# A change to a kernel

A Trainium2 kernel in Tile. Each change is traced through the code before it is run; then its result is given, and at the end why.

## The inputs

From the reference program:

~~~python
D_MODEL = 1024
BATCH = 1
SEQ = 2048
DEPTH = 2
PLE_DIM = 256
RET_HEADS = 4
RET_HEAD_DIM = 128
SB_HEADS = 4
SB_HEAD_DIM = 128
RET_WIDTH = RET_HEADS * RET_HEAD_DIM
SB_WIDTH = SB_HEADS * SB_HEAD_DIM
EVEN_WIDTH = RET_WIDTH + SB_WIDTH
EVEN_PROJ = 4 * RET_WIDTH + 4 * SB_WIDTH
RET_CHUNK = 128
SB_BLOCK = 128
ROPE_BASE = 10000.0
RWKV_HEAD_DIM = 64
RWKV_HEADS = D_MODEL // RWKV_HEAD_DIM
DECAY_LORA = 64
ICLR_LORA = 64
VRES_LORA = 32
N_EVEN = (DEPTH + 1) // 2
N_ODD = DEPTH // 2
N_VRES = max(N_ODD - 1, 0)
RMS_EPS = 1e-6
GN_EPS = 1e-5
LNX_EPS = 64e-5
kernel_name = "hybrid_retention_stickbreak_rwkv7_ple"
_drawn_inputs = setup_inputs
def setup_inputs(seed: int = 0) -> dict:
    key = jax.random.key(seed)
    ks = jax.random.split(key, 32)
    nrm = lambda kk, shape, s: jax.random.normal(kk, shape, jnp.float32) * s
    uni = lambda kk, shape: jax.random.uniform(kk, shape, jnp.float32)
    D = D_MODEL
    return {
        "x": nrm(ks[0], (BATCH, SEQ, D), 1.0),
        "p": nrm(ks[1], (DEPTH, BATCH, SEQ, PLE_DIM), 1.0),
        "norm_gain": 1.0 + nrm(ks[2], (DEPTH, D), 0.1),
        "final_gain": 1.0 + nrm(ks[3], (D,), 0.1),
        "ple_proj": nrm(ks[4], (DEPTH, PLE_DIM, D), PLE_DIM ** -0.5),
        "ple_gate": nrm(ks[5], (DEPTH, D, D), D ** -0.5),
        "even_w_in": nrm(ks[6], (N_EVEN, D, EVEN_PROJ), D ** -0.5),
        "even_w_out": nrm(ks[7], (N_EVEN, EVEN_WIDTH, D), EVEN_WIDTH ** -0.5),
        "ret_gn_gain": 1.0 + nrm(ks[8], (N_EVEN, RET_WIDTH), 0.1),
        "odd_mu": uni(ks[9], (N_ODD, 6, D)),
        "odd_w_in": nrm(ks[10], (N_ODD, 4, D, D), D ** -0.5),
        "odd_w_out": nrm(ks[11], (N_ODD, D, D), D ** -0.5),
        "rwkv_w0": -6.0 + 5.0 * uni(ks[12], (N_ODD, D)),
        "rwkv_w1": nrm(ks[13], (N_ODD, D, DECAY_LORA), D ** -0.5),
        "rwkv_w2": nrm(ks[14], (N_ODD, DECAY_LORA, D), 0.1 * DECAY_LORA ** -0.5),
        "rwkv_a0": nrm(ks[15], (N_ODD, D), 0.1),
        "rwkv_a1": nrm(ks[16], (N_ODD, D, ICLR_LORA), D ** -0.5),
        "rwkv_a2": nrm(ks[17], (N_ODD, ICLR_LORA, D), 0.1 * ICLR_LORA ** -0.5),
        "rwkv_v0": 1.0 + nrm(ks[18], (N_VRES, D), 0.1),
        "rwkv_v1": nrm(ks[19], (N_VRES, D, VRES_LORA), D ** -0.5),
        "rwkv_v2": nrm(ks[20], (N_VRES, VRES_LORA, D), 0.1 * VRES_LORA ** -0.5),
        "rwkv_k_k": 0.85 + nrm(ks[21], (N_ODD, D), 0.1),
        "rwkv_k_a": 1.0 + nrm(ks[22], (N_ODD, D), 0.1),
        "rwkv_r_k": nrm(ks[23], (N_ODD, RWKV_HEADS, RWKV_HEAD_DIM), 0.1),
        "rwkv_lnx_gain": 1.0 + nrm(ks[24], (N_ODD, D), 0.1),
        "rwkv_lnx_bias": nrm(ks[25], (N_ODD, D), 0.02),
    }
def setup_inputs(seed=0):
    import zlib
    import numpy as np
    out = dict(_drawn_inputs(seed))
    spreads = {}
    factors = {'rwkv_w1': 8.0,
     'rwkv_w2': 8.0,
     'rwkv_a0': 3.966,
     'rwkv_a1': 3.974,
     'rwkv_a2': 4.009,
     'rwkv_lnx_bias': 8.0}
    for name, (base, spread) in spreads.items():
        noise = np.random.default_rng([zlib.crc32(name.encode()), seed]).standard_normal(out[name].shape)
        drawn = base * np.exp(spread * noise) if base else spread * noise
        out[name] = __import__('jax').numpy.asarray(drawn.astype(out[name].dtype))
    for name, factor in factors.items():
        out[name] = (out[name] * factor).astype(out[name].dtype)
    return out
~~~

## The kernel

This version passes the check below. Parts that the changes do not touch are left out, as marked.

~~~python
import math
from contextlib import ExitStack
import numpy as np
import concourse.bass as bass
import concourse.tile as tile
from concourse import mybir
F32 = mybir.dt.float32
F32R = mybir.dt.float32r
AF = mybir.ActivationFunctionType
ALU = mybir.AluOpType
PSUM = bass.MemoryType.PSUM
DRAM = bass.MemoryType.DRAM
P = 128
D = 1024
S = 2048
NB = D // P
HT = 1024
NHALF = S // HT
TB = 512
NTB = HT // TB
NTT = HT // P
RH = 4
SH = 4
NH = 16
C = 64
# ... lines 26 to 45 left out
def constants():
    p = np.arange(P)
    c = np.zeros((P, C_N), np.float32)
    c[:, C_ID : C_ID + P] = np.eye(P)
    c[:, C_RET : C_RET + P] = p[:, None] <= p[None, :]
    c[:, C_SB : C_SB + P] = np.where(p[None, :] < p[:, None], 0.0, NEG)
    s, t = (p % C)[:, None], np.arange(C)[None, :]
    c[:, C_ST : C_ST + C] = s < t
    c[:, C_IN : C_IN + C] = s <= t
    c[:, C_OFF : C_OFF + C] = s // 32 < t // 32
    c[:, C_SEL] = p < 64
    c[:, C_SEL + 1] = p >= 64
    g = 1.0 - 2.0 ** (-5.0 - np.arange(RH))
    c[:, C_QS : C_QS + RH] = g[None, :] ** (p - (P - 1.0))[:, None]
    c[:, C_KS : C_KS + RH] = QK * g[None, :] ** (P - 1.0 - p)[:, None]
    c[:, C_SCAN : C_SCAN + TB] = (np.arange(TB) % C != 0)[None, :]
    inv = (10000.0 ** (-np.arange(64) / 64)).astype(np.float32)
    ang = (np.arange(S, dtype=np.float32)[:, None] * inv[None, :]).astype(np.float64)
# ... lines 64 to 71 stand in the diff
        for it in list(live):
            for _ in range(it[1]):
                try:
                    next(it[0])
                except StopIteration:
                    live.remove(it)
                    break
class Trunk:
    def __init__(self, ctx, tc, ins, out):
        self.ctx, self.tc, self.nc, self.i, self.out = ctx, tc, tc.nc, ins, out
        nc = self.nc
        pool = lambda name, bufs, **kw: ctx.enter_context(tc.tile_pool(name=name, bufs=bufs, **kw))
        self.cst = pool("cst", 1)
        self.dr = pool("dr", 1, space=DRAM)
        self.n = 0
        k = self.cst.tile([P, C_N], F32, name="k")
        nc.sync.dma_start(k, ins["c_mat"])
        self.k = k
        self.ident = k[:, C_ID : C_ID + P]
        self.identr = self.cst.tile([P, P], F32R, name="identr")
        nc.scalar.copy(self.identr, self.ident)
        self.sbmask = self.cst.tile([P, P], F32R, name="sbmask")
        nc.scalar.copy(self.sbmask, k[:, C_SB : C_SB + P])
        self.ones = self.cst.tile([P, 1], F32, name="ones")
        nc.gpsimd.memset(self.ones, 1.0)
# ... lines 97 to 99 left out
        self.ssacc = self.cst.tile([P, HT], F32, name="ssacc")
        self.gstate = self.cst.tile([P, RH, P], F32, name="gstate")
# ... lines 102 to 104 left out
        self.pc = self.cst.tile([P, NB, HT // C], F32, name="pc")
        self.dd = {}
    def open_dense(self, es):
        pool = lambda name, bufs: es.enter_context(self.tc.tile_pool(name=name, bufs=bufs))
        self.wraw, self.wp, self.act = pool("wraw", 2), pool("wp", 5), pool("act", 16)
    def u(self, s):
        self.n += 1
        return f"{s}_{self.n}"
    def load_vectors(self):
        nc, i = self.nc, self.i
        rows = [
# ... lines 116 to 126 left out
        with self.tc.tile_pool(name="vl", bufs=1) as vl, self.tc.tile_pool(name="vps", bufs=1, space=PSUM) as vps:
            t = vl.tile([n, P], F32, name="vrows")
            nc.gpsimd.memset(t, 0.0)
            for j, src in rows:
                nc.sync.dma_start(t[j * NB : (j + 1) * NB, :], src.rearrange("(b p) -> b p", p=P))
            nc.sync.dma_start(t[V_GN * NB : V_GN * NB + RH, :], i["ret_gn_gain"][0].rearrange("(b p) -> b p", p=P))
            ps = vps.tile([P, n], F32, name="vt")
            nc.tensor.transpose(ps, t, self.ident[:n, :n])
# ... lines 135 to 137 left out
        nc.vector.tensor_scalar(self.omu, v[:, V_MU * NB : (V_MU + 6) * NB], -1.0, 1.0, op0=ALU.mult, op1=ALU.add)
        self.oka = self.cst.tile([P, NB], F32, name="oka")
        nc.vector.tensor_scalar(self.oka, v[:, V_KA * NB : (V_KA + 1) * NB], -1.0, 1.0, op0=ALU.mult, op1=ALU.add)
    def col(self, which, b):
        return self.vec[:, which * NB + b : which * NB + b + 1]
    def split(self, src, hi, lo, lo_eng=None):
        nc = self.nc
        nc.scalar.copy(hi, src)
        (lo_eng or nc.vector).tensor_tensor(lo, src, hi.bitcast(F32), op=ALU.subtract)
    def weights(self, src, shape):
        nc = self.nc
        raw = self.wraw.tile(shape, F32, tag="wraw", name=self.u("wraw"))
        for dst, s in src(raw):
            nc.sync.dma_start(dst, s)
        hi = self.wp.tile(shape, F32R, tag="whi", name=self.u("whi"))
        lo = self.wp.tile(shape, F32R, tag="wlo", name=self.u("wlo"))
        self.split(raw, hi, lo, nc.gpsimd)
# ... lines 155 to 164 left out
    def mm3(self, ps, a, b, first, last):
        nc = self.nc
        nc.tensor.matmul(ps, a[0], b[0], start=first, stop=False)
        nc.tensor.matmul(ps, a[0], b[1], start=False, stop=False)
        nc.tensor.matmul(ps, a[1], b[0], start=False, stop=last)
    def proj_T(self, w, acts, evac, psp, nb=NB, m=P):
        pss = [psp.tile([P, TB], F32, tag="proj", name=self.u("pj")) for _ in range(NTB)]
# ... lines 172 to 187 left out
            pss = [psp.tile([P, TB], F32, tag="proj", name=self.u("pj")) for _ in range(2)]
# ... lines 189 to 210 left out
        nc.vector.tensor_scalar(v, src, scale, eps, op0=ALU.mult, op1=ALU.add)
# ... lines 212 to 218 left out
    def l0_norm(self, w):
# ... lines 220 to 222 left out
        with tc.tile_pool(name="n0", bufs=2) as sb, tc.tile_pool(name="n0p", bufs=2, space=PSUM) as psp:
            for tb in range(NTB):
                xs = []
                rbp = psp.tile([P, TB], F32, tag="rb", name=self.u("rbp"))
                for j in range(4):
# ... lines 228 to 231 left out
                    st = sb.tile([P, 1], F32, tag="st", name=self.u("st"), bufs=4)
# ... lines 233 to 255 left out
    def retention(self, w):
        nc, tc = self.nc, self.tc
        wi = self.i["even_w_in"][0]
        with ExitStack() as es:
            pool = lambda n, b, **kw: es.enter_context(tc.tile_pool(name=n, bufs=b, **kw))
            sb = pool("rt", 2)
            pj = pool("rtj", 4, space=PSUM)
            pq = pool("rtq", 2, space=PSUM)
            po = pool("rto", 2, space=PSUM)
            rope = sb.tile([P, NTT, 192], F32, name=self.u("rope"), tag="rope", bufs=1)
            nc.sync.dma_start(rope, self.i["c_rope"][w * HT : (w + 1) * HT, :].rearrange("(t p) c -> p t c", p=P))
            def load(h):
                res = []
                for b0 in range(0, NB, 2):
                    res.append(
# ... lines 271 to 284 left out
            def head(h, ws):
                on = sb.tile([P, NTT, P], F32, tag="on", name=self.u("on"))
                sg = sb.tile([P, NTT, P], F32, tag="sg", name=self.u("sg"))
                st = sb.tile([P, NTT, 6], F32, tag="bst", name=self.u("bst"))
                mv = sb.tile([P, NTT, 2], F32, tag="mv", name=self.u("mv"))
                gc = (1.0 - 2.0 ** (-5.0 - h)) ** P
                def tok(t, ps):
                    qk = sb.tile([P, 2, 2, 64], F32, tag="qk", name=self.u("qk"))
                    nc.scalar.activation(qk[:, 0], ps[:, 0:128], AF.Copy, scale=self.k[:, C_QS + h : C_QS + h + 1])
                    nc.scalar.activation(qk[:, 1], ps[:, 128:256], AF.Copy, scale=self.k[:, C_KS + h : C_KS + h + 1])
# ... lines 295 to 299 left out
                    cosb = rope[:, t, 0:64].unsqueeze(1).unsqueeze(1).to_broadcast([P, 2, 2, 64])
                    sinb = rope[:, t, 64:192].rearrange("p (h f) -> p h f", h=2).unsqueeze(1).to_broadcast([P, 2, 2, 64])
                    nc.vector.tensor_tensor(ra, qk, cosb, op=ALU.mult)
                    nc.gpsimd.tensor_tensor(rb, qk[:, :, ::-1, :], sinb, op=ALU.mult)
                    nc.vector.tensor_tensor(ra, ra, rb, op=ALU.add)
# ... lines 305 to 308 left out
                    tp = pq.tile([P, 4, P], F32, tag="tp", name=self.u("tp"))
                    nc.tensor.transpose(tp[:, 0], rf[:, 0:128], self.ident)
                    nc.tensor.transpose(tp[:, 1], rf[:, 128:256], self.ident)
                    qkT = sb.tile([P, 2, P], F32, tag="qkT", name=self.u("qkT"))
                    nc.scalar.copy(qkT, tp[:, 0:2])
                    yield
                    nc.tensor.matmul(tp[:, 2], qkT[:, 1], qkT[:, 0], start=True, stop=True)
                    sT = sb.tile([P, P], F32, tag="sT", name=self.u("sT"))
                    nc.vector.tensor_tensor(sT, tp[:, 2], self.k[:, C_RET : C_RET + P], op=ALU.mult)
                    yield
                    ob = po.tile([P, 2, P], F32, tag="ob", name=self.u("ob"))
# ... lines 320 to 322 left out
                    nc.vector.scalar_tensor_tensor(self.gstate[:, h], ob[:, 1], gc, tst, op0=ALU.mult, op1=ALU.add)
                    nc.vector.bn_stats(st[:, t], ob[:, 0])
                    nc.vector.bn_aggr(mv[:, t], st[:, t])
                    nc.scalar.copy(on[:, t], ob[:, 0])
                    yield
                queue = []
                for _ in self.proj_N(ws, self.hn, lambda t, ps: queue.append(tok(t, ps)), pj):
# ... lines 330 to 335 left out
                rs = self.rsqrt(sb, mv[:, :, 1], 1.0, GN_EPS, NTT, "rs")
                mx = self.dr.tile([P, HT], F32, name=self.u("mx"))
                self.mixed[h] = mx
                yield
                for q in range(2):
                    tp = pq.tile([P, 4, P], F32, tag="tp", name=self.u("tq"))
                    for j in range(4):
# ... lines 343 to 347 left out
                        nc.tensor.transpose(tp[:, j], on[:, t], self.ident)
                        yield
                    mo = sb.tile([P, TB], F32, tag="mo", name=self.u("mo"))
                    nc.scalar.activation(mo, tp.rearrange("p a b -> p (a b)"), AF.Copy, scale=self.col(V_GN, h))
                    nc.sync.dma_start(mx[:, q * TB : (q + 1) * TB], mo)
                    yield
            yield from chain(lambda h=h: head(h, load(h)) for h in range(RH))
    def stick(self, w):
        nc, tc, dd = self.nc, self.tc, self.dd
        wi = self.i["even_w_in"][0]
# ... lines 358 to 367 stand in the diff
                def evac(t, ps):
                    vt = sb.tile([P, 2, 512], F32R, tag="pst", name=self.u("vt"))
                    self.split(ps, vt[:, 0], vt[:, 1])
                    for j in range(2):
                        nc.sync.dma_start(dd["v", w][j, :, t], vt[:, j].bitcast(F32))
                yield from self.proj_N(ws, self.hn, evac, pj)
            def proj(h):
                for nm, c0 in (("k", 2560), ("q", 2048), ("g", 3584)):
                    wt = self.w_cols(wi, c0 + h * P)
                    dd[nm, h, w] = self.dr.tile([1 if nm == "g" else 2, P, HT], F32, name=self.u("d" + nm))
                    def evac(t, ps):
                        dst = dd[nm, h, w]
                        sl = slice(t * TB, (t + 1) * TB)
                        st = sb.tile([P, 2, TB], F32R, tag="pst", name=self.u("pst"))
                        hi, lo = st[:, 0], st[:, 1]
                        if nm == "k":
                            self.split(ps, hi, lo)
                        elif nm == "q":
                            nc.scalar.activation(hi, ps, AF.Copy, scale=QK)
                            nc.vector.scalar_tensor_tensor(
                                lo, ps, QK, hi.bitcast(F32), op0=ALU.mult, op1=ALU.subtract
                            )
                        else:
                            nc.scalar.copy(hi.bitcast(F32), ps)
# ... lines 392 to 497 stand in the diff
        with ExitStack() as es:
            pool = lambda n, b, **kw: es.enter_context(tc.tile_pool(name=n, bufs=b, **kw))
            hp = pool("tlh", 16)
            sb = pool("tl", 2)
            pj = pool("tlj", 4, space=PSUM)
            pp = pool("tlp", 2, space=PSUM)
            pt = pool("tlt", 2, space=PSUM)
            wt = self.w_cols(w_out, 0)
            mx = self.new_acts()
            for d in range(NB):
                for t in range(NTB):
                    sl = slice(t * TB, (t + 1) * TB)
                    m = sb.tile([P, TB], F32, tag="m", name=self.u("m"))
                    nc.sync.dma_start(m, mixed(d, sl))
                    if gates(d, sl) is not None:
# ... lines 513 to 516 left out
                    self.split(m, mx[d][0][:, sl], mx[d][1][:, sl], nc.gpsimd)
            hs = [tuple(hp.tile([P, HT], F32R, tag="hp", name=self.u("hp")) for _ in range(2)) for _ in range(NB)]
            for ob in range(NB):
                def evac(t, ps):
                    sl = slice(t * TB, (t + 1) * TB)
                    r = sb.tile([P, TB], F32, tag="r", name=self.u("r"))
                    nc.sync.dma_start(r, resid[ob][:, sl])
                    nc.vector.tensor_tensor(r, ps, r, op=ALU.add)
                    self.split(r, hs[ob][0][:, sl], hs[ob][1][:, sl], nc.gpsimd)
                nwt = self.w_cols(w_out, (ob + 1) * P) if ob + 1 < NB else None
                for _ in self.proj_T(wt, mx, evac, pj):
                    pass
                wt = nwt
            pT = self.new_acts(2)
            for q in range(NTB):
                tps = [pt.tile([P, 4, P], F32, tag="pt", name=self.u("pt")) for _ in range(2)]
                for j in range(4):
                    r0 = w * HT + (q * 4 + j) * P
                    pr = sb.tile([P, PLE], F32, tag="m", name=self.u("pr"))
                    nc.sync.dma_start(pr, i["p"][l, 0, r0 : r0 + P, :])
                    for d in range(2):
                        nc.tensor.transpose(tps[d][:, j], pr[:, d * P : (d + 1) * P], self.ident)
                sl = slice(q * TB, (q + 1) * TB)
                for d in range(2):
                    self.split(tps[d].rearrange("p a b -> p (a b)"), pT[d][0][:, sl], pT[d][1][:, sl])
            h1 = []
            for ob in range(NB):
                wg = self.w_cols(i["ple_gate"][l], ob * P)
                wq = self.w_cols(i["ple_proj"][l], ob * P, nb=2)
                if l == 0:
                    h1.append(self.dr.tile([P, HT], F32, name=self.u("h1")))
                else:
                    h1.append(self.act.tile([P, HT], F32, tag="act", name=self.u("h2")))
                def evac(t, ps):
                    sl = slice(t * TB, (t + 1) * TB)
                    g = sb.tile([P, TB], F32, tag="g", name=self.u("g"))
                    nc.scalar.activation(g, ps, AF.Sigmoid)
                    q = pp.tile([P, TB], F32, tag="pp", name=self.u("pp"))
                    for d in range(2):
                        self.mm3(
# ... lines 557 to 560 left out
                    nc.gpsimd.tensor_tensor(
                        o, hs[ob][0][:, sl].bitcast(F32), hs[ob][1][:, sl].bitcast(F32), op=ALU.add
                    )
                    nc.vector.tensor_tensor(o, o, g, op=ALU.add)
                    if ob == 0:
                        nc.scalar.activation(self.ssacc[:, sl], o, AF.Square)
                    else:
                        nc.scalar.activation(g, o, AF.Square)
                        nc.gpsimd.tensor_tensor(self.ssacc[:, sl], self.ssacc[:, sl], g, op=ALU.add)
                    if l == 0:
                        nc.sync.dma_start(h1[ob][:, sl], o)
                    else:
                        nc.scalar.activation(h1[ob][:, sl], o, AF.Copy, scale=self.col(V_GF, ob))
                for _ in self.proj_T(wg, hs, evac, pj):
                    pass
            if l == 0:
                return h1
            rs = self.token_rstd(sb, pt)
            for t in range(NTT):
                o = [sb.tile([P, TB], F32, tag="o", name=self.u("fo")) for _ in range(2)]
                for q in range(2):
                    tp = pt.tile([P, 4, P], F32, tag="pt", name=self.u("ft"))
                    for j in range(4):
                        nc.tensor.transpose(tp[:, j], h1[q * 4 + j][:, t * P : (t + 1) * P], self.ident)
# ... lines 585 to 591 left out
        ps = psp.tile([P, NTT], F32, tag="pt", name=self.u("ssp"))
# ... lines 593 to 595 left out
    def l1_proj(self, w, h1):
        nc, tc, i = self.nc, self.tc, self.i
        wi = i["odd_w_in"][0]
        dr = lambda shp, nm: self.dr.tile(shp, F32, name=self.u(nm))
# ... lines 600 to 606 left out
        with ExitStack() as es:
# ... lines 608 to 611 left out
            pj = pool("pjj", 4, space=PSUM)
# ... lines 613 to 617 left out
                rbp = pj.tile([P, TB], F32, tag="proj", name=self.u("rbp"))
# ... lines 619 to 641 left out
            def mix(p):
                xs = []
                for d in range(NB):
# ... lines 645 to 647 left out
                    for t in range(NTB):
                        a = sb.tile([P, TB], F32, tag="mxa", name=self.u("mxa"), bufs=2)
                        sl = slice(t * TB, (t + 1) * TB)
                        nc.scalar.activation(
# ... lines 652 to 654 left out
                            scale=self.omu[:, p * NB + d : p * NB + d + 1],
# ... lines 656 to 668 left out
            def run(p, evacs, xs):
                wt = self.w_cols(wi[p], 0)
                for ob in range(NB):
                    nwt = self.w_cols(wi[p], (ob + 1) * P) if ob + 1 < NB else None
                    yield from self.proj_T(wt, xs, evacs(ob), pj)
                    wt = nwt
# ... lines 675 to 677 left out
            ssp = pst.tile([P, NTT, NH], F32, tag="pt", name=self.u("ssk"))
# ... lines 679 to 707 left out
            pm = [pj.tile([P, TB], F32, tag="proj", name=self.u("pm")) for _ in range(NTB)]
# ... lines 709 to 747 left out
            bnp = pst.tile([P, NTT, 2, NB], F32, tag="pt", name=self.u("bnp"))
            def prep():
# ... lines 750 to 755 left out
                for ob in range(NB):
                    for t in range(NTB):
                        sl = slice(t * TB, (t + 1) * TB)
                        T = lambda tag, **kw: sb.tile([P, TB], F32, tag=tag, name=self.u(tag), **kw)
                        cs = lambda x: x.rearrange("p (c t) -> p c t", t=C)
# ... lines 761 to 786 left out
                        for j in range(4):
                            nc.tensor.matmul(
                                rnp[:, j * P : (j + 1) * P],
                                rnx[:, j].rearrange("p a b -> p (a b)"),
                                self.ident,
# ... lines 792 to 796 left out
                        nc.vector.tensor_tensor_scan(
                            L, self.k[:, C_SCAN : C_SCAN + TB], sg, 0.0, op0=ALU.mult, op1=ALU.add
# ... lines 799 to 801 left out
                        nc.scalar.activation(pw[:, :, 1 : C + 1], cs(L), AF.Exp, scale=-DEC)
                        nc.gpsimd.tensor_copy(self.pc[:, ob, t * NC : (t + 1) * NC], pw[:, :, C])
                        en = T("sg")
                        nc.scalar.activation(en, L, AF.Exp, scale=DEC)
                        yield
                        kp = T("kp")
                        nc.vector.tensor_scalar(
                            kp, a, self.col(V_KA, ob), self.oka[:, ob : ob + 1], op0=ALU.mult, op1=ALU.add
                        )
                        nc.gpsimd.tensor_tensor(kp, kp, k, op=ALU.mult)
                        nc.vector.scalar_tensor_tensor(k, k, self.col(V_KK, ob), rnp, op0=ALU.mult, op1=ALU.mult)
                        rk = T("L")
                        nc.vector.scalar_tensor_tensor(rk, kp, self.col(V_RK, ob), r, op0=ALU.mult, op1=ALU.mult)
# ... lines 815 to 825 left out
                        nc.vector.tensor_tensor(ar[:, :, 0], cs(k), pw[:, :, 0:C], op=ALU.mult)
                        nc.gpsimd.tensor_tensor(ar[:, :, 1], cs(r), pw[:, :, 1 : C + 1], op=ALU.mult)
                        nc.vector.tensor_tensor(a, a, k, op=ALU.mult)
                        for par in range(2):
                            hs = slice(64 * par, 64 * par + 64)
                            nc.vector.tensor_tensor(kb[hs, :, par], cs(a)[hs], cs(en)[hs], op=ALU.mult)
                            nc.gpsimd.tensor_tensor(kb[hs, :, 1 - par], cs(kp)[hs], cs(en)[hs], op=ALU.mult)
# ... lines 833 to 835 left out
            def dense():
                yield from v_proj()
                yield from g_proj()
            interleave((dense(), 2), (prep(), 1))
            bon = sb.tile([P, NTT, 2, NB], F32, tag="a", name=self.u("bon"))
            nc.scalar.copy(bon, bnp)
# ... lines 842 to 844 left out
    def recur(self, w, es, lean=False):
        nc, tc, i = self.nc, self.tc, self.i
        yT = self.dr.tile([P, NB, HT], F32, name=self.u("yT"))
        pool = lambda n, b, **kw: es.enter_context(tc.tile_pool(name=n, bufs=b, **kw))
        one = pool("rc1", 1)
        sb = pool("rc", 2)
        pg = pool("rcg", 1 if lean else 2, space=PSUM)
        pt = pool("rct", 1 if lean else 3, space=PSUM)
        px = pool("rcx", 1 if lean else 2, space=PSUM)
        py = pool("rcy", 1, space=PSUM)
        dr = pool("rcd", 2, space=DRAM)
        ahead = 3 if lean else 4
        m_st, m_off = self.k[:, C_ST : C_ST + P], self.k[:, C_OFF : C_OFF + C]
        half = lambda par: slice(64 * par, 64 * par + 64)
        NCH = HT // C
        st = [{} for _ in range(NCH)]
        T = lambda tag, shape, bufs: sb.tile(shape, F32, tag=tag, name=self.u(tag), bufs=bufs)
        lnx = []
        for nm in ("rwkv_lnx_gain", "rwkv_lnx_bias"):
            t = one.tile([P, NB, C], F32, name=self.u("lnx"))
            for par in range(2):
                src = i[nm][0].rearrange("(o s c) -> s o c", s=2, c=C)[par]
                nc.sync.dma_start(t[half(par)], src.unsqueeze(0).to_broadcast([C, NB, C]))
            lnx.append(t)
        bonus = one.tile([P, NCH, NB], F32, name=self.u("bon"))
        for par in range(2):
            nc.sync.dma_start(bonus[half(par)], self.d_b[par].rearrange("(c t) o -> t c o", t=C))
# ... lines 872 to 879 stand in the diff
            for par in range(2):
                nc.sync.dma_start(d["xr"][half(par), par], self.d_ar[half(par), :, s])
            d["kb"] = T("kb", [P, NB, 2, C], ahead - 1)
            nc.sync.dma_start(d["kb"], self.d_kb[:, :, s])
        def load_v(s):
            d = st[s]
            d["w"] = T("w", [P, 2, 2, NB, C], 2)
            for par in range(2):
# ... lines 888 to 890 left out
        def gram(s):
            d = st[s]
# ... lines 893 to 896 left out
            else:
                d["na"] = st[s - 1]["na"]
            na = d["na"]
            for g in range(2):
                obs = slice(4 * g, 4 * g + 4)
                for par in range(2):
# ... lines 903 to 908 left out
                    bc = lambda m: m.unsqueeze(1).to_broadcast([64, 4, m.shape[1]])
# ... lines 910 to 912 left out
                    nc.scalar.activation(na[br, obs, c], ps[br, :, 0:C], AF.Copy, scale=-1.0)
# ... lines 914 to 916 left out
            nc.gpsimd.tensor_tensor(
                d["aoff"], na[:, :, c], m_off.unsqueeze(1).to_broadcast([P, NB, C]), op=ALU.mult
            )
            yield
        def base(p):
            na = st[2 * p]["na"].rearrange("p o c t -> p (o c) t")
            nad = dr.tile([4, 16, 32, 32], F32, tag="nad", name=self.u("nad"))
            for b in range(4):
                o = (b % 2) * 32
                nc.sync.dma_start(nad[b].rearrange("u r t -> r u t"), na[b * 32 : (b + 1) * 32, :, o : o + 32])
# ... lines 927 to 941 stand in the diff
                            wb[:, j, m + 1 :], nb[:, m, m + 1 :], wb[:, j, m : m + 1], wb[:, j, m + 1 :],
                            op0=ALU.mult, op1=ALU.add,
                        )
                else:
                    nc.vector.tensor_tensor(
                        pr[:, :k, :n],
                        nb[:, m, m + 1 :].unsqueeze(1).to_broadcast([P, k, n]),
                        wb[:, :k, m : m + 1].to_broadcast([P, k, n]),
                        op=ALU.mult,
                    )
# ... lines 952 to 958 stand in the diff
                nc.sync.dma_start(by_q[q], wb[q::2])
            tdiag = tds[p % 2].rearrange("p o c t -> p (o c) t")
            for b in range(4):
                o = (b % 2) * 32
                nc.sync.dma_start(
                    tdiag[b * 32 : (b + 1) * 32, :, o : o + 32],
                    td[b * 16 : (b + 1) * 16].rearrange("u r t -> r u t"),
                )
            yield "scatter"
        def heads(ps, lhs, rhs):
# ... lines 969 to 973 left out
        def kbt(s):
            d = st[s]
            d["kbt"] = T("kbt", [P, NB, P], 2)
            for g in range(2):
                ps = pt.tile([P, 4, P], F32, tag="t", name=self.u("kt"))
                for j in range(4):
                    nc.tensor.transpose(ps[:, j], d["kb"][:, 4 * g + j].rearrange("p a b -> p (a b)"), self.ident)
                nc.scalar.copy(d["kbt"][:, 4 * g : 4 * g + 4], ps)
                yield
        def chunk(s):
            d = st[s]
# ... lines 985 to 994 left out
            nc.scalar.copy(xs, ps)
            yield
            ps = pt.tile([P, NB, C], F32, tag="t", name=self.u("f"))
            heads(ps, d["aoff"], t32)
            f = T("f", [P, NB, C], 1)
            nc.scalar.copy(f, ps)
            yield
            ps = pt.tile([P, NB, C], F32, tag="t", name=self.u("tt"))
            heads(ps, f, tdiag)
            tt = T("tt", [P, NB, C], 1)
            nc.vector.tensor_tensor(tt, ps, tdiag, op=ALU.add)
# ... lines 1006 to 1009 left out
            heads(ps, tt, xs)
            for par in range(2):
                nc.scalar.activation(uv[half(par), par], ps[half(par)], AF.Copy, scale=-1.0)
# ... lines 1013 to 1021 left out
            for par in range(2):
                hs = half(par)
                nx = self.sstate if s == NCH - 1 else st[s + 1]["w"][:, 0, par]
                nc.vector.tensor_tensor(tmp[hs], ps[hs], sv[hs, par], op=ALU.add)
                (nc.gpsimd if par else nc.vector).tensor_tensor(
                    nx[hs], tmp[hs], self.pc[hs, :, s].unsqueeze(2).to_broadcast([64, NB, C]), op=ALU.mult
# ... lines 1028 to 1038 left out
            nc.scalar.copy(y, ps)
            vt = d["vt"] = T("vt", [P, NB, C], 2)
            for par in range(2):
                nc.sync.dma_start(
                    vt[half(par)].rearrange("t o f -> t (o f)"), self.d_v[par, s * C : (s + 1) * C, :]
                )
            yield
        def post(s):
            d = st[s]
            y, vt = d["y"], d["vt"]
            bc = lambda x: x.unsqueeze(2).to_broadcast([P, NB, C])
            mean, var = T("mean", [P, NB], 2), T("var", [P, NB], 2)
            sq = T("sq", [P, NB, C], 1)
            nc.vector.tensor_reduce(mean, y, axis=mybir.AxisListType.X, op=ALU.add)
# ... lines 1053 to 1056 left out
            nc.vector.tensor_reduce(var, sq, axis=mybir.AxisListType.X, op=ALU.add)
# ... lines 1058 to 1060 left out
            nc.gpsimd.tensor_tensor(vt, vt, bc(bonus[:, s]), op=ALU.mult)
            nc.gpsimd.tensor_tensor(y, y, lnx[0], op=ALU.mult)
            nc.vector.tensor_tensor(vt, vt, lnx[1], op=ALU.add)
            yield
            nc.vector.tensor_tensor(y, y, vt, op=ALU.add)
            yield
            ps = pt.tile([P, 4, P], F32, tag="t", name=self.u("yt"))
            for j in range(4):
                nc.tensor.transpose(ps[:, j], y[:, 2 * j : 2 * j + 2].rearrange("p a b -> p (a b)"), self.ident)
            if s % 2 == 0:
                d["yo"] = T("yo", [P, 4, 2, 2, C], 1)
            else:
                d["yo"] = st[s - 1]["yo"]
            nc.scalar.copy(d["yo"][:, :, :, s % 2], ps.rearrange("p a (s t) -> p a s t", s=2))
            if s % 2:
                ts = slice((s - 1) * C, (s + 1) * C)
                for o2 in range(2):
                    for par in range(2):
                        nc.sync.dma_start(
                            yT[half(par), o2::2, ts],
# ... lines 1081 to 1083 left out
        def main():
            load_v(0)
            w0 = st[0]["w"]
# ... lines 1087 to 1090 left out
            for s in range(3):
                yield from gram(s)
# ... lines 1093 to 1095 left out
                if s == 0:
                    yield from kbt(s)
            yield from b
            b, ps_ = None, None
            for s in range(NCH):
# ... lines 1101 to 1119 left out
                yield from go("qbggbpqbgbqbpgbqgbkbpkqbpbqbpb")
                for n in "gkpq":
                    if n in gens:
                        for _ in gens[n]:
                            yield
                if s % 2 == 0:
                    b = base(s // 2 + 1) if s + 2 < NCH else None
                    if b:
                        yield next(b)
                elif "b" in gens:
                    for _ in gens["b"]:
                        yield
                    b = None
# ... lines 1133 to 1146 stand in the diff
                    lambda d, sl: self.mixed[d][:, sl],
# ... lines 1148 to 1160 stand in the diff
        try:
            next(queue[0])
        except StopIteration:
            queue.pop(0)
def pipeline(gens, n, depth):
    live = []
    for g in gens:
        for _ in range(n):
            next(g)
            yield
        live.append(g)
        if len(live) > depth:
            for _ in live.pop(0):
                yield
    for g in live:
        for _ in g:
            yield
# ... lines 1178 to 1196 left out
    "odd_mu", "odd_w_in", "odd_w_out", "rwkv_w0", "rwkv_w1", "rwkv_w2", "rwkv_a0", "rwkv_a1", "rwkv_a2",
    "rwkv_k_k", "rwkv_k_a", "rwkv_r_k", "rwkv_lnx_gain", "rwkv_lnx_bias",
]
def build(tc, ins, out):
    with ExitStack() as ctx:
        Trunk(ctx, tc, ins, out).run()
def kernel(**inputs):
    import concourse.bacc as bacc
    from concourse.bass_utils import run_bass_kernel_spmd
# ... lines 1206 to 1212 stand in the diff
        ins[name] = nc.dram_tensor(f"in_{name}", a.shape, mybir.dt.from_np(a.dtype), kind="ExternalInput").ap()
    out = nc.dram_tensor("out_0", (1, S, D), F32, kind="ExternalOutput").ap()
    with tile.TileContext(nc) as tc:
        build(tc, ins, out)
    r = run_bass_kernel_spmd(nc, [arrays], core_ids=[0])
    return r.results[0]["out_0"]
~~~

## The check

Each version is built for the chip and then run in the instruction-level simulator with its race detector on. The run must end, and the outputs must be finite and agree with the reference within bounds. A version can fail by a data race, a semaphore race, a deadlock, NaN or inf, wrong values, a read of memory that it has not written, or a refusal by the build. The simulator fills memory that was never written with NaN and refuses most reads of bytes that still belong to an earlier tile. Tile gives a tile its slot at its first write; tiles of one tag take their slots in the order in which the code first writes them, while other ready work may be reordered; a deadlock over slots is found when the kernel is built.

## Change 1, to the kernel above

~~~diff
--- before.py
+++ after.py
@@ -64,8 +64,7 @@
     rope = np.concatenate([np.cos(ang), -np.sin(ang), np.sin(ang)], 1).astype(np.float32)
     row = 2 * np.arange(16)[None, :, None] + (p % 2)[:, None, None]
     col = np.arange(32)[None, None, :]
-    m32 = np.stack([row < col, row == col], 1).astype(np.float32)
-    return c, rope, m32
+    return c, rope, (row == col).astype(np.float32)
 def interleave(*gens):
     live = [[g, n] for g, n in gens]
     while live:
@@ -358,10 +357,7 @@
         with ExitStack() as es:
             pool = lambda n, b, **kw: es.enter_context(tc.tile_pool(name=n, bufs=b, **kw))
             sb = pool("sk", 2)
-            pj = pool("skj", 2, space=PSUM)
-            pz = pool("skz", 2, space=PSUM)
-            pt = pool("skt", 2, space=PSUM)
-            po = pool("sko", 2, space=PSUM)
+            pj = pool("skj", 4 if w else 2, space=PSUM)
             def vproj():
                 ws = [self.w_rows(wi, b0, 3072) for b0 in range(0, NB, 2)]
                 dd["v", w] = self.dr.tile([2, P, NTT, 512], F32, name=self.u("dv"))
@@ -392,106 +388,118 @@
                         for j in range(dst.shape[0]):
                             nc.sync.dma_start(dst[j, :, sl], st[:, j].bitcast(F32))
                     yield from self.proj_T(wt, self.hn, evac, pj)
-            def attn(h):
-                mx = self.dr.tile([P, HT], F32, name=self.u("mx"))
-                self.mixed[RH + h] = mx
-                kv = {}
-                for g in (0, 1) if w == 0 else (2, 1, 0, 3):
-                    g0 = (g % 2) * 512
-                    kt = sb.tile([P, 2, 512], F32R, tag="kg", name=self.u("kg"), bufs=4)
-                    nc.gpsimd.dma_start(kt, dd["k", h, g // 2][:, :, g0 : g0 + 512].rearrange("j p t -> p j t"))
-                    vt = sb.tile([P, 2, 4, P], F32R, tag="vg", name=self.u("vg"), bufs=4)
-                    for j in range(2):
-                        nc.gpsimd.dma_start(
-                            vt[:, j], dd["v", g // 2][j, :, (g % 2) * 4 : (g % 2) * 4 + 4, h * P : (h + 1) * P]
-                        )
-                    kv[g] = (kt, vt)
-                def unit(qp, g, st):
-                    i0 = w * NTT + qp * 2
-                    carry = st["carry"]
-                    kt, vt = kv[g]
-                    ts = slice(qp * 256, (qp + 1) * 256)
-                    if "q" not in st:
-                        st["q"] = sb.tile([P, 2, 256], F32R, tag="q", name=self.u("q"))
-                        nc.gpsimd.dma_start(st["q"], dd["q", h, w][:, :, ts].rearrange("j p t -> p j t"))
-                    q = st["q"]
-                    nk = [min(4, i0 + qi - 4 * g + 1) for qi in range(2)]
-                    wt = []
-                    for qi in range(2):
-                        kw = nk[qi] * P
-                        qc = slice(qi * P, (qi + 1) * P)
-                        z = pz.tile([P, 512], F32, tag="z", name=self.u("z"))
-                        nc.tensor.matmul(z[:, :kw], q[:, 0, qc], kt[:, 0, :kw], start=True, stop=False)
-                        nc.tensor.matmul(z[:, :kw], q[:, 0, qc], kt[:, 1, :kw], start=False, stop=False)
-                        if i0 + qi - 4 * g < 4:
-                            nc.tensor.matmul(z[:, kw - P : kw], self.identr, self.sbmask, start=False, stop=False)
-                        nc.tensor.matmul(z[:, :kw], q[:, 1, qc], kt[:, 0, :kw], start=False, stop=True)
-                        z = z[:, :kw]
-                        be = sb.tile([P, 512], F32, tag="be", name=self.u("be"), bufs=4)[:, :kw]
-                        om = sb.tile([P, 512], F32, tag="om", name=self.u("om"), bufs=2)[:, :kw]
-                        rr = sb.tile([P, 513], F32, tag="rr", name=self.u("rr"), bufs=3)
-                        nc.scalar.activation(om, z, AF.Sigmoid, scale=-1.0)
-                        nc.scalar.activation(be, z, AF.Sigmoid)
-                        if carry[qi] is None:
-                            nc.gpsimd.memset(rr[:, kw : kw + 1], 1.0)
-                        else:
-                            nc.gpsimd.tensor_copy(rr[:, kw : kw + 1], carry[qi])
-                        nc.vector.tensor_tensor_scan(
-                            rr[:, 0:kw][:, ::-1],
-                            om[:, ::-1],
-                            self.ones.to_broadcast([P, kw]),
-                            rr[:, kw : kw + 1],
-                            op0=ALU.mult,
-                            op1=ALU.mult,
-                        )
-                        carry[qi] = rr[:, 0:1]
-                        nc.gpsimd.tensor_tensor(be, be, rr[:, 1 : kw + 1], op=ALU.mult)
-                        c = be
-                        wt.append(c)
-                        yield
-                    wT = [sb.tile([P, 4, 256], F32R, tag=f"wT{j}", name=self.u("wT")) for j in range(2)]
-                    for qi in range(2):
-                        n = nk[qi]
-                        tp = pt.tile([P, 4, P], F32, tag="tp", name=self.u("tp"))
-                        for j in range(n):
-                            nc.tensor.transpose(tp[:, j], wt[qi][:, j * P : (j + 1) * P], self.ident)
-                        cs = slice(qi * P, (qi + 1) * P)
-                        self.split(tp[:, :n], wT[0][:, :n, cs], wT[1][:, :n, cs])
-                        yield
-                    if "ot" not in st:
-                        st["ot"] = po.tile([P, 256], F32, tag="ot", name=self.u("ot"))
-                    ot = st["ot"]
-                    last = nk[1] - 1
-                    for j in range(nk[1]):
-                        cs = slice(0 if j < nk[0] else P, 256)
-                        self.mm3(
-                            ot[:, cs],
-                            (vt[:, 0, j], vt[:, 1, j]),
-                            (wT[0][:, j, cs], wT[1][:, j, cs]),
-                            g == (i0 + 1) // 4 and j == 0,
-                            g == 0 and j == last,
-                        )
-                    if g == 0:
-                        mo = sb.tile([P, 256], F32, tag="mo", name=self.u("mo"))
-                        nc.scalar.copy(mo, ot)
-                        nc.sync.dma_start(mx[:, ts], mo)
-                    yield
-                units = []
-                for qp in range(4):
-                    st = {"carry": [None, None]}
-                    units += [unit(qp, g, st) for g in range((w * NTT + qp * 2 + 1) // 4, -1, -1)]
-                yield from pipeline(units, 2, 1)
             for _ in vproj():
                 pass
             for _ in proj(0):
                 pass
-            for h in range(SH):
-                a = attn(h)
+            if w:
+                for h in range(1, SH):
+                    for _ in proj(h):
+                        pass
+                return
+            for h, a in enumerate(self.attention(w, es)):
                 if h + 1 < SH:
-                    interleave((a, 1 if w == 0 else 3), (proj(h + 1), 1))
+                    interleave((a, 1), (proj(h + 1), 1))
                 else:
                     for _ in a:
                         pass
+    def attention(self, w, es, lean=False):
+        nc, tc, dd = self.nc, self.tc, self.dd
+        pool = lambda n, b, **kw: es.enter_context(tc.tile_pool(name=n, bufs=b, **kw))
+        sb = pool("at", 2)
+        pz = pool("atz", 2, space=PSUM)
+        pt = pool("att", 1 if lean else 2, space=PSUM)
+        po = pool("ato", 1 if lean else 2, space=PSUM)
+        def attn(h):
+            mx = self.dr.tile([P, HT], F32, name=self.u("mx"))
+            self.mixed[RH + h] = mx
+            kv = {}
+            for g in (0, 1) if w == 0 else (2, 1, 0, 3):
+                g0 = (g % 2) * 512
+                kt = sb.tile([P, 2, 512], F32R, tag="kg", name=self.u("kg"), bufs=4)
+                nc.gpsimd.dma_start(kt, dd["k", h, g // 2][:, :, g0 : g0 + 512].rearrange("j p t -> p j t"))
+                vt = sb.tile([P, 2, 4, P], F32R, tag="vg", name=self.u("vg"), bufs=4)
+                for j in range(2):
+                    nc.gpsimd.dma_start(
+                        vt[:, j], dd["v", g // 2][j, :, (g % 2) * 4 : (g % 2) * 4 + 4, h * P : (h + 1) * P]
+                    )
+                kv[g] = (kt, vt)
+            def unit(qp, g, st):
+                i0 = w * NTT + qp * 2
+                carry = st["carry"]
+                kt, vt = kv[g]
+                ts = slice(qp * 256, (qp + 1) * 256)
+                if "q" not in st:
+                    st["q"] = sb.tile([P, 2, 256], F32R, tag="q", name=self.u("q"))
+                    nc.gpsimd.dma_start(st["q"], dd["q", h, w][:, :, ts].rearrange("j p t -> p j t"))
+                q = st["q"]
+                nk = [min(4, i0 + qi - 4 * g + 1) for qi in range(2)]
+                wt = []
+                for qi in range(2):
+                    kw = nk[qi] * P
+                    qc = slice(qi * P, (qi + 1) * P)
+                    z = pz.tile([P, 512], F32, tag="z", name=self.u("z"))
+                    nc.tensor.matmul(z[:, :kw], q[:, 0, qc], kt[:, 0, :kw], start=True, stop=False)
+                    nc.tensor.matmul(z[:, :kw], q[:, 0, qc], kt[:, 1, :kw], start=False, stop=False)
+                    if i0 + qi - 4 * g < 4:
+                        nc.tensor.matmul(z[:, kw - P : kw], self.identr, self.sbmask, start=False, stop=False)
+                    nc.tensor.matmul(z[:, :kw], q[:, 1, qc], kt[:, 0, :kw], start=False, stop=True)
+                    z = z[:, :kw]
+                    be = sb.tile([P, 512], F32, tag="be", name=self.u("be"), bufs=3 if lean else 4)[:, :kw]
+                    om = sb.tile([P, 512], F32, tag="om", name=self.u("om"), bufs=2)[:, :kw]
+                    rr = sb.tile([P, 513], F32, tag="rr", name=self.u("rr"), bufs=3)
+                    nc.scalar.activation(om, z, AF.Sigmoid, scale=-1.0)
+                    nc.scalar.activation(be, z, AF.Sigmoid)
+                    if carry[qi] is None:
+                        nc.gpsimd.memset(rr[:, kw : kw + 1], 1.0)
+                    else:
+                        nc.gpsimd.tensor_copy(rr[:, kw : kw + 1], carry[qi])
+                    nc.vector.tensor_tensor_scan(
+                        rr[:, 0:kw][:, ::-1],
+                        om[:, ::-1],
+                        self.ones.to_broadcast([P, kw]),
+                        rr[:, kw : kw + 1],
+                        op0=ALU.mult,
+                        op1=ALU.mult,
+                    )
+                    carry[qi] = rr[:, 0:1]
+                    nc.gpsimd.tensor_tensor(be, be, rr[:, 1 : kw + 1], op=ALU.mult)
+                    c = be
+                    wt.append(c)
+                    yield
+                wT = [sb.tile([P, 4, 256], F32R, tag=f"wT{j}", name=self.u("wT"), bufs=1 if lean else 2) for j in range(2)]
+                for qi in range(2):
+                    n = nk[qi]
+                    tp = pt.tile([P, 4, P], F32, tag="tp", name=self.u("tp"))
+                    for j in range(n):
+                        nc.tensor.transpose(tp[:, j], wt[qi][:, j * P : (j + 1) * P], self.ident)
+                    cs = slice(qi * P, (qi + 1) * P)
+                    self.split(tp[:, :n], wT[0][:, :n, cs], wT[1][:, :n, cs])
+                    yield
+                if "ot" not in st:
+                    st["ot"] = po.tile([P, 256], F32, tag="ot", name=self.u("ot"))
+                ot = st["ot"]
+                last = nk[1] - 1
+                for j in range(nk[1]):
+                    cs = slice(0 if j < nk[0] else P, 256)
+                    self.mm3(
+                        ot[:, cs],
+                        (vt[:, 0, j], vt[:, 1, j]),
+                        (wT[0][:, j, cs], wT[1][:, j, cs]),
+                        g == (i0 + 1) // 4 and j == 0,
+                        g == 0 and j == last,
+                    )
+                if g == 0:
+                    mo = sb.tile([P, 256], F32, tag="mo", name=self.u("mo"))
+                    nc.scalar.copy(mo, ot)
+                    nc.sync.dma_start(mx[:, ts], mo)
+                yield
+            units = []
+            for qp in range(4):
+                st = {"carry": [None, None]}
+                units += [unit(qp, g, st) for g in range((w * NTT + qp * 2 + 1) // 4, -1, -1)]
+            yield from pipeline(units, 2, 1)
+        return [attn(h) for h in range(SH)]
     def tail(self, l, w, mixed, gates, resid):
         nc, tc, i = self.nc, self.tc, self.i
         w_out = i["even_w_out"][0] if l == 0 else i["odd_w_out"][0]
@@ -872,8 +880,8 @@
         tds = [one.tile([P, NB, 2, C], F32, name=self.u("tds")) for _ in range(2)]
         for t in tds:
             nc.gpsimd.memset(t, 0.0)
-        m32 = one.tile([P, 2, 16, 32], F32, name=self.u("m32"))
-        nc.sync.dma_start(m32, i["c_m32"])
+        eye = one.tile([P, 16, 32], F32, name=self.u("eye"))
+        nc.sync.dma_start(eye, i["c_eye"])
         def load(s):
             d = st[s]
             d["xr"] = T("xr", [P, 2, NB, 2, C], ahead + 1)
@@ -927,15 +935,13 @@
             nb = T("nb", [P, 32, 32], 1)
             flat = nad.rearrange("b u r t -> (b u) (r t)")
             wb = T("wb", [P, 16, 32], 1)
-            rows = nad.rearrange("b u (j q) t -> q (b u) j t", q=2)
+            nc.gpsimd.tensor_copy(wb, eye)
             for q in range(2):
                 nc.sync.dma_start(nb[q::2].rearrange("u r t -> u (r t)"), flat)
-                nc.sync.dma_start(wb[q::2], rows[q])
             yield "gather"
             pr = T("prd", [P, 16, 32], 1)
-            nc.vector.tensor_tensor(wb, wb, m32[:, 0], op=ALU.mult)
-            for m in range(1, 31):
-                n, k = 31 - m, (m + 1) // 2
+            for m in range(31):
+                n, k = 31 - m, m // 2 + 1
                 if k <= 2:
                     for j in range(k):
                         nc.vector.scalar_tensor_tensor(
@@ -952,7 +958,6 @@
                     nc.vector.tensor_tensor(wb[:, :k, m + 1 :], wb[:, :k, m + 1 :], pr[:, :k, :n], op=ALU.add)
                 if m % 2 == 0:
                     yield
-            nc.vector.tensor_tensor(wb, wb, m32[:, 1], op=ALU.add)
             td = dr.tile([64, 32, 32], F32, tag="td", name=self.u("td"))
             by_q = td.rearrange("u (j q) t -> q u j t", q=2)
             for q in range(2):
@@ -1133,14 +1138,26 @@
             yield from post(NCH - 1)
         return main(), yT
     def run(self):
+        self.dd = {}
+        rec = {}
         for w in range(NHALF):
             with ExitStack() as es:
                 self.open_dense(es)
-                self.mixed, self.dd = {}, getattr(self, "dd", {})
+                self.mixed = {}
                 self.l0_norm(w)
                 for _ in self.retention(w):
                     pass
                 self.stick(w)
+            if w:
+                with ExitStack() as es:
+                    r, rec[w - 1] = self.recur(w - 1, es, lean=True)
+                    heads = self.attention(w, es, lean=True)
+                    def attn():
+                        for a in heads:
+                            yield from a
+                    interleave((attn(), 1), (r, 3))
+            with ExitStack() as es:
+                self.open_dense(es)
                 h1 = self.tail(
                     0,
                     w,
@@ -1148,13 +1165,15 @@
                     lambda d, sl: None if d < RH else self.dd["g", d - RH, w][0, :, sl],
                     self.xT,
                 )
-                dg = self.l1_proj(w, h1)
-            with ExitStack() as es:
-                rec, yT = self.recur(w, es)
-                for _ in rec:
-                    pass
-            with ExitStack() as es:
-                self.open_dense(es)
+                self.later = getattr(self, "later", []) + [(h1, self.l1_proj(w, h1))]
+        with ExitStack() as es:
+            r, rec[NHALF - 1] = self.recur(NHALF - 1, es)
+            for _ in r:
+                pass
+        with ExitStack() as es:
+            self.open_dense(es)
+            for w, (h1, dg) in enumerate(self.later):
+                yT = rec[w]
                 self.tail(1, w, lambda d, sl: yT[:, d, sl], lambda d, sl: dg[d][:, sl], h1)
 def step(queue):
     if queue:
@@ -1206,7 +1225,7 @@
     nc = bacc.Bacc("TRN2", target_bir_lowering=False, num_devices=1)
     arrays, ins = {}, {}
     given = {n: inputs[n] for n in _INS}
-    given["c_mat"], given["c_rope"], given["c_m32"] = constants()
+    given["c_mat"], given["c_rope"], given["c_eye"] = constants()
     for name, a in given.items():
         a = np.ascontiguousarray(a)
         arrays[f"in_{name}"] = a
~~~

### Trace

1. Hunks in order.
 - `constants()`: third array becomes `(row == col)`, [128,16,32], instead of a stacked [128,2,16,32].
 - `stick`: pools `skz`, `skt`, `sko` go; `skj` has 4 bufs for w=1, else 2. For w=1 all projections run and it returns.
 - `attention`: new method with pools `at`, `atz`, `att`, `ato`; `lean` shrinks `att`, `ato`, `be`, `wT0`, `wT1`.
 - `recur`: `m32` becomes `eye` [P,16,32].
 - `base`: `wb` starts as a copy of `eye`; the loop covers m=0..30 with `k = m // 2 + 1`; both mask operations go.
 - `run`: recurrence 0 runs beside attention of half 1; recurrence 1 runs after the loop; both layer-1 tails run last.
 - `kernel`: input `c_eye` replaces `c_m32`.

2. Constant. `row` is [128,16,1] with value 2j + p%2 and `col` is [1,1,32], so the comparison broadcasts to [128,16,32]. `.astype(np.float32)` matches the F32 tile `eye`. The key `c_eye` becomes an entry of `ins` in the loop over `given`, and `nc.sync.dma_start(eye, i["c_eye"])` writes all of the tile before the copy reads it. The name and shape close.

3. Is the new solve the same arithmetic? Formerly row i of `wb` held N[i, i+1:], later updated for m>i, with identity added at the end. Now row i starts as e_i.
 - m=0: k=1, n=31. Row j=0 on even partitions is row 0, with `wb[0,0]=1`, so its columns 1..31 become N[0,1:]. On odd partitions it is row 1, where column 0 is 0 and nothing is added.
 - m=1: k=1. Row 0 gains N[0,1]·N[1,2:]; row 1 has 1 at column 1 and gains N[1,2:].
 - m=2: k=2, rows up to 3; row 3 has 0 at column 2 and is unchanged.
 - m=15: k=8, rows 0..15, all that can be nonzero at column 15.
 - m=30: k=16, n=1, inside `pr` [P,16,32]; only column 31 changes.
 Each step gives X = I + XN with strictly upper N. The final identity is already present, and lower entries stay 0, so neither mask is missing. The values agree with the old solve.

4. Could the unmasked part of `nb` enter? Reads are `nb[:, m, m+1:]`, the strict upper part only, and the two gather DMAs fill all 128 partitions. The GpSimd copy is SBUF to SBUF, legal for that engine, and covers every element of `wb`. Tile orders it before the Vector updates and after the earlier `wb`'s scatter DMAs, since the tag has one slot. Closed.

5. Yield count of `base`: formerly even m from 2 to 30 gave 15 yields; now 0 to 30 gives 16. Could the last part be skipped? In the printed odd-s branch, `for _ in gens["b"]: yield` drains what `go` left, and the prologue uses `yield from b`. The extra yield only moves work. How `go` treats yielded values is left out; the strings "gather" and "scatter" are unchanged.

6. Half 0 in `stick`. PSUM: `skj` 2 + `atz` 2 + `att` 2 + `ato` 2 = 8 banks, each tile at most 2 KiB, against the eight banks the Trainium skill's PSUM page gives. `proj(0)` has run before the first attention generator; `attn(h)` reads `dd["k", h, 0]` only at its first `next`, by which time `proj(h)` was exhausted by the previous `interleave`. The generator list is built early but its bodies are lazy. The SBUF tags merely moved from `sk` to `at`, so there is no growth.

7. Half 1 in `stick`. `vproj` and `proj(0..3)` write k, q, g and v into `dd` DRAM tiles. `attn` for w=1 loads g=(2,1,0,3), thus `dd["k",h,0]`, `dd["k",h,1]` and both v tiles, all written. `self.dd` is created once, so half 0's entries survive. `self.mixed` is cleared before retention, not before attention, so entries 0..3 come from retention and 4..7 from attention before `tail` reads them.

8. PSUM in the joint section. `rcg` 1, `rct` 1, `rcx` 1, `rcy` 1 are four; `atz` 2, `att` 1, `ato` 1 are four. Eight in all if each recurrence pool holds one bank-sized tag, which agrees with 2+3+2+1=8 in the non-lean form. It fits.

9. Does lean attention deadlock over `be` with 3 slots? `pipeline(units, 2, 1)` writes be0, be1 of unit u, then be0', be1' of u+1, before unit u's transposes in code order. The fourth write needs be0 released. be0's last reader is the qi=0 transpose group of unit u, which needs only one `tp` slot and its own inputs. That slot is freed by unit u-1's split, which needs `wT`, freed by unit u-2's matmuls. Nothing in that chain needs be1', and ready work may be scheduled ahead of it. No cycle.

10. `rr` has 3 slots: rr1' needs rr0 free, whose last reader is the carry copy into rr0', earlier in code. `wT` with one slot: unit u-1's matmuls precede unit u's splits because u-1 is drained first. `ot` with one slot: the next qp's first `ot` matmul comes after `nc.scalar.copy(mo, ot)` of the previous qp. For w=1, qp=0 gives i0=8 and g=2,1,0: start falls at g=2, j=0 and stop at g=0. At j=0 `cs` is 0:256, so `start` covers the full tile.

11. Lean recurrence slots: `xr` 4, `kb` 2. With ahead 3, suppose step s loads s+3; then kb(s+3) takes the slot of kb(s+1), last read by kbt(s+1), which `go` runs as "k" after "g". kbt(s+1) waits for the single `rct` slot; printed users of that tag (`f`, `tt`, `yt`) belong to chunk s and post s-1 and do not need gram(s+3). kbt itself evacuates with `nc.scalar.copy` before each yield. No cycle in the printed code; the load call and gram's PSUM lines are left out.

12. State order across halves. `recur(0)` reads `self.pc`, `d_ar`, `d_kb`, `d_v`, `d_b` as left by `l1_proj(0)`. `interleave` runs it to the end before `l1_proj(1)` overwrites `pc` and rebinds those names. `recur(1)` follows `l1_proj(1)`, and `sstate` from s=15 of half 0 is written earlier. `ssacc` is written by `tail(0,w)` and used by `l1_proj(w)` next, before any tail of layer 1.

13. Tiles crossing closed pools. `hn` occupies the first dense set and ends with `stick`. `resid` is `self.xT`, read by DMA; its allocation is left out. `act` has 16 slots and `hn` as hi/lo pairs over 8 blocks would take all of them, so `xT` in `act` is implausible. `h1` for layer 0 is explicitly `self.dr`. `dg` and `yT` already crossed a dense pool reopening in the old order.

14. Final loop: `yT`, `dg` and `h1` are bound per iteration and used inside the call; `rec[0]` and `rec[1]` both exist. The second tail's 16 `act` tiles wait for the first tail's readers, all earlier in code. The `w` in the layer-0 lambdas is also used inside its own iteration.

15. SBUF in the joint section. Attention lean: kg 16384 + vg 16384 + q 4096 + be 6144 + om 4096 + rr about 6.2 KiB + wT 8192 + mo 2048, about 62 KiB. The recurrence's printed large tiles (xr 32768, w 16384, kb 8192, kbt 8192, tds 8192) leave room beneath the roughly 208 KiB the Trainium skill's SBUF page gives, but several tags are left out and the total cannot be formed. The dense pools are closed here.

16. Weighing. No certain fault appears. The riskiest new access is half 1's attention beside recurrence 0; its inputs are closed by the loop `for h in range(1, SH)` over `proj(h)` and its slots by steps 9 to 11. The remaining doubts are the unformed SBUF total and a slot cycle in unseen recurrence lines. The forecast is a pass.

Verdict before the run: it passes the check (chance of passing: 82 in 100).

### Result

The version passed the check.

## Why change 1 passed

A near version deadlocked:

~~~text
DeadlockException: Deadlock detected!
Tile vg_3155_16487 (needed by I-16488, InstDMACopy from kernel.py::423) is waiting for a slot of tag 'vg' of pool 'at' (bufs=4); all of that tag's slots are held by vg_2700_13792, vg_2702_13797, vg_2704_13802, vg_2706_13807.
Tile kg_3154_16485 (needed by I-16486, InstDMACopy from kernel.py::420) is waiting for a slot of tag 'kg' of pool 'at' (bufs=4); all of that tag's slots are held by kg_2699_13790, kg_2701_13795, kg_2703_13800, kg_2705_13805.
Tile rr_2735_13909 (needed by I-13912, InstTensorCopy from kernel.py::456) is waiting for a slot of tag 'rr' of pool 'at' (bufs=2); all of that tag's slots are held by rr_2711_13819, rr_2727_13880.
[cut]
~~~

From that version to this one:

~~~diff
--- before.py
+++ after.py
@@ -448,5 +448,5 @@
                     be = sb.tile([P, 512], F32, tag="be", name=self.u("be"), bufs=3 if lean else 4)[:, :kw]
                     om = sb.tile([P, 512], F32, tag="om", name=self.u("om"), bufs=2)[:, :kw]
-                    rr = sb.tile([P, 513], F32, tag="rr", name=self.u("rr"), bufs=2 if lean else 3)
+                    rr = sb.tile([P, 513], F32, tag="rr", name=self.u("rr"), bufs=3)
                     nc.scalar.activation(om, z, AF.Sigmoid, scale=-1.0)
                     nc.scalar.activation(be, z, AF.Sigmoid)
~~~

The tightest place is the carry ring in `unit`. A unit writes one `rr` per `qi`, and its successor in the same `qp` first writes its own `rr` with `nc.gpsimd.tensor_copy(rr[:, kw : kw + 1], carry[qi])`, which reads column 0 of the predecessor's tile.

With `bufs=2` both slots hold the predecessor's pair. The new tile's first write must wait for a slot. The older tile is released only after its last reader, which is that same copy, so the copy waits for itself. The near version's message fits: `rr_2735_13909`, needed by an `InstTensorCopy`, waits while `rr_2711_13819` and `rr_2727_13880` hold both slots. That this is the first carried unit of the lean attention is likely; the waiting `kg` and `vg` loads are likely downstream.

With `bufs=3` the copy for `qi=0` takes the third slot and frees the older `qi=0` tile. The copy for `qi=1` takes that slot and frees the older `qi=1` tile, leaving one free slot for the next unit. Three is therefore the least count for this first-write order. The rule comes from the code together with Tile's slot at first write; the message confirms it.

On a chip. No chip run of this version is shown, and a pass in the simulator leaves that open.

The trace in hindsight. The forecast was right. Step 10 decided it: it names the carry copy as the last reader of `rr0` and counts three slots, though it does not say that two would fail.

Step 15 is false in one figure: "rr about 6.2 KiB". Three slots of 513 fp32, each 2052 bytes padded to 2080, take 6240 bytes, 6.09 KiB; the 62 KiB total still holds.

Step 11 rested on left-out load and gram lines, step 12 partly on unseen `l1_proj` writes, step 13 on a guess about `xT`. Step 14's 16 `act` tiles rest on the unseen `new_acts`, and printed `h2` tiles add eight. The pass settles, for the checker, the unformed SBUF total and the feared slot cycle in the recurrence.

To carry over. Recount this when buffer counts shrink to fit two phases side by side.
